# Sum-of-squares accumulation in the down-projection of the feed-forward phase: work shared between the Vector and Pool engines, with its own rotating scratch tile

A Trainium2 kernel in Tile, reviewed for correctness before it was run.

## The reference

~~~python
import jax, jax.numpy as jnp
from jax import lax
import numpy as np
D_MODEL = 1024
BATCH = 1
SEQ = 1024
DEPTH = 2
DEC_BATCH = 8
DEC_SEQ = 4
PAST_LEN = 2048
PAGE_SIZE = 128
N_HEADS = 16
N_KV_HEADS = 4
HEAD_DIM = 64
GROUP = N_HEADS // N_KV_HEADS
WINDOW = 128
BLOCK = WINDOW
D_RNN = D_MODEL
N_LRU_BLOCKS = 4
LRU_BLOCK = D_RNN // N_LRU_BLOCKS
CONV_WIDTH = 4
LRU_C = 8.0
D_FF = -(-8 * D_MODEL // (3 * 256)) * 256
N_ATTN_LAYERS = (DEPTH + 1) // 2
N_REC_LAYERS = DEPTH // 2
EPS = 1e-6
NEG_INF = -1e30
kernel_name = "hybrid_swa_sink_rglru_decoder_step"
def rms_norm(x, g):
    xf = x.astype(jnp.float32)
    y = xf * lax.rsqrt(jnp.mean(xf * xf, axis=-1, keepdims=True) + EPS)
    return (y * g.astype(jnp.float32)).astype(x.dtype)
def alibi_slopes():
    return 2.0 ** (-8.0 * jnp.arange(1, N_HEADS + 1, dtype=jnp.float32) / N_HEADS)
def qkv_proj(h, w_qkv):
    B, T, _ = h.shape
    qkv = h @ w_qkv
    q = qkv[..., :N_HEADS * HEAD_DIM].reshape(B, T, N_KV_HEADS, GROUP, HEAD_DIM)
    k = qkv[..., N_HEADS * HEAD_DIM:(N_HEADS + N_KV_HEADS) * HEAD_DIM].reshape(B, T, N_KV_HEADS, HEAD_DIM)
    v = qkv[..., (N_HEADS + N_KV_HEADS) * HEAD_DIM:].reshape(B, T, N_KV_HEADS, HEAD_DIM)
    return q, k, v
def sink_attend(q, k, v, dist, valid, sinks):
    s = jnp.einsum('...qkgd,...skd->...kgqs', q, k, preferred_element_type=jnp.float32) * (HEAD_DIM ** -0.5)
    slopes = alibi_slopes().reshape(N_KV_HEADS, GROUP, 1, 1)
    s = jnp.where(valid, s - slopes * dist.astype(jnp.float32), NEG_INF)
    sink = jnp.broadcast_to(sinks.astype(jnp.float32).reshape(N_KV_HEADS, GROUP, 1, 1), s.shape[:-1] + (1,))
    p = jax.nn.softmax(jnp.concatenate([s, sink], axis=-1), axis=-1)[..., :-1]
    return jnp.einsum('...kgqs,...skd->...qkgd', p.astype(v.dtype), v)
def swa_prompt(h, w_qkv, w_o, sinks):
    B, S, _ = h.shape
    nb = S // BLOCK
    q, k, v = qkv_proj(h, w_qkv)
    qb = q.reshape(B, nb, BLOCK, N_KV_HEADS, GROUP, HEAD_DIM)
    kb = k.reshape(B, nb, BLOCK, N_KV_HEADS, HEAD_DIM)
    vb = v.reshape(B, nb, BLOCK, N_KV_HEADS, HEAD_DIM)
    zk = jnp.zeros_like(kb[:, :1])
    kk = jnp.concatenate([jnp.concatenate([zk, kb[:, :-1]], axis=1), kb], axis=2)
    vv = jnp.concatenate([jnp.concatenate([zk, vb[:, :-1]], axis=1), vb], axis=2)
    qi = jnp.arange(BLOCK)[:, None]
    si = jnp.arange(2 * BLOCK)[None, :]
    dist = qi - si + BLOCK
    band = (dist >= 0) & (dist <= WINDOW)
    key_pos = jnp.arange(nb)[:, None, None] * BLOCK - BLOCK + si
    valid = (band[None] & (key_pos >= 0))[:, None, None]
    o = sink_attend(qb, kk, vv, dist, valid, sinks)
    y = o.reshape(B, S, N_HEADS * HEAD_DIM) @ w_o
    return y, k[:, S - WINDOW:], v[:, S - WINDOW:]
def swa_sample(h, cache_k, cache_v, w_qkv, w_o, sinks):
    B, T, _ = h.shape
    q, k, v = qkv_proj(h, w_qkv)
    kk = jnp.concatenate([cache_k.astype(k.dtype), k], axis=1)
    vv = jnp.concatenate([cache_v.astype(v.dtype), v], axis=1)
    qi = jnp.arange(T)[:, None]
    si = jnp.arange(WINDOW + T)[None, :]
    dist = qi - si + WINDOW
    valid = (dist >= 0) & (dist <= WINDOW)
    o = sink_attend(q, kk, vv, dist, valid, sinks)
    y = o.reshape(B, T, N_HEADS * HEAD_DIM) @ w_o
    return y, kk[:, T:], vv[:, T:]
def lru_combine(left, right):
    a1, b1 = left
    a2, b2 = right
    return a1 * a2, a2 * b1 + b2
def recurrent_block(h, conv_state, h0, w_in, conv_w, conv_b, w_rg, b_rg, w_ig, b_ig, lam, w_out):
    B, T, _ = h.shape
    gate, xb = jnp.split(h @ w_in, 2, axis=-1)
    xp = jnp.concatenate([conv_state.astype(xb.dtype), xb], axis=1)
    xc = sum((xp[:, j:j + T] * conv_w[j] for j in range(CONV_WIDTH)), conv_b)
    xr = xc.reshape(B, T, N_LRU_BLOCKS, LRU_BLOCK)
    r = jax.nn.sigmoid(jnp.einsum('btnc,ncd->btnd', xr, w_rg) + b_rg.reshape(N_LRU_BLOCKS, LRU_BLOCK)).reshape(B, T, D_RNN)
    i = jax.nn.sigmoid(jnp.einsum('btnc,ncd->btnd', xr, w_ig) + b_ig.reshape(N_LRU_BLOCKS, LRU_BLOCK)).reshape(B, T, D_RNN)
    log_a = -LRU_C * r.astype(jnp.float32) * jax.nn.softplus(-lam.astype(jnp.float32))
    a = jnp.exp(log_a)
    b = jnp.sqrt(-jnp.expm1(2.0 * log_a)) * (i * xc).astype(jnp.float32)
    b = b.at[:, 0].add(a[:, 0] * h0.astype(jnp.float32))
    _, hs = lax.associative_scan(lru_combine, (a, b), axis=1)
    y = (hs.astype(h.dtype) * jax.nn.gelu(gate)) @ w_out
    return y, xp[:, T:], hs[:, -1]
def swiglu(h, w_in, w_out):
    g, u = jnp.split(h @ w_in, 2, axis=-1)
    return (jax.nn.silu(g) * u) @ w_out
def setup_inputs(seed: int = 0) -> dict:
    key = jax.random.key(seed)
    ks = jax.random.split(key, 24)
    f32 = jnp.float32
    nrm = lambda k, shape, s: jax.random.normal(k, shape, f32) * s
    qkv_w = (N_HEADS + 2 * N_KV_HEADS) * HEAD_DIM
    u = jax.random.uniform(ks[20], (N_REC_LAYERS, D_RNN), f32, minval=0.9, maxval=0.999)
    a_base = u ** (1.0 / LRU_C)
    return {
        "x_prompt": nrm(ks[0], (BATCH, SEQ, D_MODEL), 1.0),
        "x_sample": nrm(ks[1], (DEC_BATCH, DEC_SEQ, D_MODEL), 1.0),
        "cache_k": nrm(ks[2], (N_ATTN_LAYERS, DEC_BATCH, WINDOW, N_KV_HEADS, HEAD_DIM), 1.0),
        "cache_v": nrm(ks[3], (N_ATTN_LAYERS, DEC_BATCH, WINDOW, N_KV_HEADS, HEAD_DIM), 1.0),
        "state_conv": nrm(ks[4], (N_REC_LAYERS, DEC_BATCH, CONV_WIDTH - 1, D_RNN), 1.0),
        "state_h": nrm(ks[5], (N_REC_LAYERS, DEC_BATCH, D_RNN), 0.5),
        "attn_norm": 1.0 + nrm(ks[6], (N_ATTN_LAYERS, D_MODEL), 0.02),
        "w_qkv": nrm(ks[7], (N_ATTN_LAYERS, D_MODEL, qkv_w), D_MODEL ** -0.5),
        "w_attn_out": nrm(ks[8], (N_ATTN_LAYERS, N_HEADS * HEAD_DIM, D_MODEL), (N_HEADS * HEAD_DIM) ** -0.5),
        "attn_sinks": nrm(ks[9], (N_ATTN_LAYERS, N_HEADS), 1.0),
        "rec_norm": 1.0 + nrm(ks[10], (N_REC_LAYERS, D_MODEL), 0.02),
        "w_rec_in": nrm(ks[11], (N_REC_LAYERS, D_MODEL, 2 * D_RNN), D_MODEL ** -0.5),
        "conv_w": nrm(ks[12], (N_REC_LAYERS, CONV_WIDTH, D_RNN), CONV_WIDTH ** -0.5),
        "conv_b": nrm(ks[13], (N_REC_LAYERS, D_RNN), 0.1),
        "w_rgate": nrm(ks[14], (N_REC_LAYERS, N_LRU_BLOCKS, LRU_BLOCK, LRU_BLOCK), LRU_BLOCK ** -0.5),
        "b_rgate": nrm(ks[15], (N_REC_LAYERS, D_RNN), 0.1),
        "w_igate": nrm(ks[16], (N_REC_LAYERS, N_LRU_BLOCKS, LRU_BLOCK, LRU_BLOCK), LRU_BLOCK ** -0.5),
        "b_igate": nrm(ks[17], (N_REC_LAYERS, D_RNN), 0.1),
        "lru_lambda": jnp.log(a_base) - jnp.log1p(-a_base),
        "w_rec_out": nrm(ks[18], (N_REC_LAYERS, D_RNN, D_MODEL), D_RNN ** -0.5),
        "ffn_norm": 1.0 + nrm(ks[19], (DEPTH, D_MODEL), 0.02),
        "w_ffn_in": nrm(ks[21], (DEPTH, D_MODEL, 2 * D_FF), D_MODEL ** -0.5),
        "w_ffn_out": nrm(ks[22], (DEPTH, D_FF, D_MODEL), D_FF ** -0.5),
        "final_norm": 1.0 + nrm(ks[23], (D_MODEL,), 0.02),
    }
def reference(x_prompt, x_sample, cache_k, cache_v, state_conv, state_h, attn_norm, w_qkv, w_attn_out, attn_sinks, rec_norm, w_rec_in, conv_w, conv_b, w_rgate, b_rgate, w_igate, b_igate, lru_lambda, w_rec_out, ffn_norm, w_ffn_in, w_ffn_out, final_norm):
    xp, xs = x_prompt, x_sample
    nk_p, nv_p, nk_s, nv_s = [], [], [], []
    nc_p, nh_p, nc_s, nh_s = [], [], [], []
    for layer in range(DEPTH):
        j = layer // 2
        if layer % 2 == 0:
            yp, kp, vp = swa_prompt(rms_norm(xp, attn_norm[j]), w_qkv[j], w_attn_out[j], attn_sinks[j])
            ys, ks_, vs_ = swa_sample(rms_norm(xs, attn_norm[j]), cache_k[j], cache_v[j], w_qkv[j], w_attn_out[j], attn_sinks[j])
            nk_p.append(kp); nv_p.append(vp); nk_s.append(ks_); nv_s.append(vs_)
        else:
            rec_w = (w_rec_in[j], conv_w[j], conv_b[j], w_rgate[j], b_rgate[j], w_igate[j], b_igate[j], lru_lambda[j], w_rec_out[j])
            zc = jnp.zeros((xp.shape[0], CONV_WIDTH - 1, D_RNN), xp.dtype)
            zh = jnp.zeros((xp.shape[0], D_RNN), jnp.float32)
            yp, cp, hp = recurrent_block(rms_norm(xp, rec_norm[j]), zc, zh, *rec_w)
            ys, cs, hs = recurrent_block(rms_norm(xs, rec_norm[j]), state_conv[j], state_h[j], *rec_w)
            nc_p.append(cp); nh_p.append(hp); nc_s.append(cs); nh_s.append(hs)
        xp = xp + yp
        xs = xs + ys
        xp = xp + swiglu(rms_norm(xp, ffn_norm[layer]), w_ffn_in[layer], w_ffn_out[layer])
        xs = xs + swiglu(rms_norm(xs, ffn_norm[layer]), w_ffn_in[layer], w_ffn_out[layer])
    y_prompt = rms_norm(xp, final_norm)
    y_sample = rms_norm(xs, final_norm)
    return (y_prompt, y_sample, jnp.stack(nk_p), jnp.stack(nv_p), jnp.stack(nk_s), jnp.stack(nv_s), jnp.stack(nc_p), jnp.stack(nh_p), jnp.stack(nc_s), jnp.stack(nh_s))
_drawn_inputs = setup_inputs
def setup_inputs(seed=0):
    import zlib
    import numpy as np
    out = dict(_drawn_inputs(seed))
    spreads = {}
    factors = {'attn_norm': 2.724,
     'rec_norm': 7.824,
     'b_rgate': 2.717,
     'ffn_norm': 2.865,
     'final_norm': 24.272,
     'b_igate': 4.093}
    for name, (base, spread) in spreads.items():
        noise = np.random.default_rng([zlib.crc32(name.encode()), seed]).standard_normal(out[name].shape)
        drawn = base * np.exp(spread * noise) if base else spread * noise
        out[name] = __import__('jax').numpy.asarray(drawn.astype(out[name].dtype))
    for name, factor in factors.items():
        out[name] = (out[name] * factor).astype(out[name].dtype)
    return out
~~~

## The kernel before

This version passed the check below.

Parts that the change does not touch are left out, as marked.

~~~python
from contextlib import ExitStack
import concourse.bass as bass
import concourse.tile as tile
from concourse import mybir
F32 = mybir.dt.float32
F32R = mybir.dt.float32r
AF = mybir.ActivationFunctionType
OP = mybir.AluOpType
PSUM = bass.MemoryType.PSUM
P = 128
D = 1024
KB = D // P
FF = 2816
NF = FF // P
HD = 64
NH = 16
NKV = 4
SEQ = 1024
NB = SEQ // P
DB, DS = 8, 4
NS = DB * DS
EPS = 1e-6
BIG = -1e33
OFF = [0, 384, 768]
WID = [384, 384, 288]
NT = 3
NV = 6
VW = 192
NRAW = 2
NSLOT = 18
MAN = {mybir.EngineType.PE, mybir.EngineType.SP}
WMAX = 384
WARM = 20
NP0 = 1
PRI = 60
NSH = 4
POOLED = [(), (5, 7), (2, 5)]
VEC = {}
_o = 0
for _n, _w in (("attn_norm", 8), ("ffn0", 8), ("rec_norm", 8), ("ffn1", 8), ("final", 8),
               ("cw0", 8), ("cw1", 8), ("cw2", 8), ("cw3", 8), ("cb", 8), ("brg", 8), ("big", 8),
               ("lam", 8), ("sc", 192), ("sh", 64)):
    VEC[_n] = _o
    _o += _w
NVEC = _o
GAP = None
QSC, DIST, SSINK = 0, 8, 264
NCONST = 264
class Slots:
# ... lines 50 to 55 left out
class Weight:
    def __init__(self, src, ext=False):
        self.src, self.ext, self.t, self.slot, self.raw = src, ext, None, None, None
    def prep(self, k, early=False):
        nc = k.nc
        ok = [s for s in k.wslots.free if self.ext or s[0] is k.gw]
        if not ok:
            return False
        self.slot = ok[0]
        k.wslots.free.remove(self.slot)
        raw = self.raw = k.gw.tile([P, 1024], F32, name=k.nm("raw"), tag="raw", bufs=NRAW)
        nc.sync.dma_start(raw, self.src)
        self.t = self.slot[0].tile([P, 2, 1024], F32R, name=k.nm("w"), tag=self.slot[1])
# ... lines 69 to 71 left out
        else:
            nc.vector.tensor_tensor(self.t[:, 1, :], raw, self.t[:, 0, :].bitcast(F32), OP.subtract)
        return True
    def free(self, k):
        k.wslots.put(self.slot)
class Sums:
    def __init__(self, pair):
        self.pair, self.t, self.slots = pair, None, None
    def prep(self, k):
        nc = k.nc
        if len(k.wslots.free) < 2:
            return False
        self.slots = [k.wslots.get(), k.wslots.get()]
        tt = nc.vector.tensor_tensor
        g, u = (w.raw for w in self.pair)
        c, d = self.t = [s[0].tile([P, 2, 1024], F32R, name=k.nm("w"), tag=s[1]) for s in self.slots]
# ... lines 88 to 95 left out
        tt(d[:, 1, :], g, d[:, 0, :].bitcast(F32), OP.subtract)
        return True
    def free(self, k):
        for s in self.slots:
            k.wslots.put(s)
class Part:
    def __init__(self):
        self.t, self.slot = None, None
    def fill(self, k, raw):
        nc, pin = k.nc, k.tc.keep_in_program_order if k.pinned else lambda x: x
        self.slot = k.wslots.get()
        self.t = self.slot[0].tile([P, 2, 1024], F32R, name=k.nm("w"), tag=self.slot[1])
        pin(nc.scalar.activation(self.t[:, 0, :], raw, AF.Copy))
        pin(nc.vector.tensor_tensor(self.t[:, 1, :], raw, self.t[:, 0, :].bitcast(F32), OP.subtract))
    def free(self, k):
        k.wslots.put(self.slot)
class Mixed:
    def __init__(self, src):
        self.src, self.w, self.s = src, Part(), Part()
    def load(self, k):
        self.raw = k.gw.tile([P, 1024], F32, name=k.nm("raw"), tag="raw", bufs=NRAW)
        k.nc.sync.dma_start(self.raw, self.src)
    def parts(self, k):
        self.w.fill(k, self.raw)
        a, b, c, d = (self.raw[:, i * 256:(i + 1) * 256] for i in range(4))
        tt = k.nc.gpsimd.tensor_tensor
        tt(d, c, d, OP.add)
        tt(c, a, c, OP.subtract)
# ... lines 124 to 135 left out
class Gate:
    def __init__(self):
        self.t, self.open = None, False
    def prep(self, k):
        return self.open
class Operand:
    def __init__(self, src, W, slots):
        self.src, self.W, self.slots, self.t, self.slot = src, W, slots, None, None
    def prep(self, k):
        ok = [x for x in self.slots if x[1].free]
        if not ok:
            return False
        self.pool, self.home = ok[0]
        self.slot = self.home.get()
        t = self.pool().tile([P, 2, 2, WMAX], F32, name=k.nm("o"), tag=self.slot)
        k.nc.sync.dma_start(t[:, :, :, :self.W], self.src())
        self.t = t.bitcast(F32R)
        return True
    def free(self, k):
        self.home.put(self.slot)
# ... lines 156 to 161 left out
def merge(main, *sides):
    out, pos = [], [0] * len(sides)
    n = max(len(main), 1)
    for i, it in enumerate(main):
        out.append(it)
        for k, s in enumerate(sides):
            to = len(s) * (i + 1) // n
            while pos[k] < to:
                pos[k] += 1
                if s[pos[k] - 1] is GAP and i < n - 1:
# ... lines 172 to 175 left out
def weave(main, rounds):
# ... lines 177 to 180 left out
    for i, (before, after) in enumerate(rounds):
        to = total * (i + 1) // n
        out += before
        while pos < len(main) and (done < to or i == n - 1 or not isinstance(main[pos], Item)):
            done += isinstance(main[pos], Item)
            out.append(main[pos])
# ... lines 187 to 189 left out
class Kern:
    def __init__(self, tc, I, O):
        self.tc, self.nc, self.I, self.O = tc, tc.nc, I, O
        self.uid = 0
    def nm(self, s):
        self.uid += 1
        return f"{s}_{self.uid}"
    def act_tile(self, shape, dt, name):
        s = self.slots.get()
        return self.gp.tile(shape, dt, name=self.nm(name), tag=s), s
    def freeall(self, xs):
        for x in xs:
            self.slots.put(x[1])
    def bank(self, kind="mm"):
        return self.psp.tile([P, 512], F32, name=self.nm(kind), tag=kind, bufs=self.psb[kind])
    def tmp(self, shape, tag, dt=F32, bufs=2):
        return self.tp.tile(shape, dt, name=self.nm(tag), tag=tag, bufs=bufs)
    def prep_next(self, early=True):
        assert self.todo.pop(0).prep(self, early)
    def early_lows(self):
        for i in range(2):
            w, raw = self.early[i]
            for h in range(2):
                c = slice(h * 512, h * 512 + 512)
                self.nc.gpsimd.tensor_tensor(w[:, 1, c], raw[:, c], w[:, 0, c].bitcast(F32), OP.subtract)
    def drive(self, items):
        need = [w for it in items if isinstance(it, Item) for w in it.order]
# ... lines 217 to 220 left out
        for it in items:
# ... lines 222 to 225 left out
            else:
# ... lines 227 to 235 left out
                if post:
                    post()
    def mm3(self, out, wh, wl, xh, xl, first, last, more=False):
        mm = lambda *a, **k: self.nc.tensor.matmul(*a, skip_group_check=more, **k)
        mm(out, wh, xh, start=first, stop=False)
        mm(out, wh, xl, start=False, stop=False)
        mm(out, wl, xh, start=False, stop=last)
    def proj(self, w, xs, W):
        ps = self.bank()
        for kb in range(KB):
            self.proj_part(ps, w, xs, W, kb)
        return ps
    def proj_item(self, w, xs, W, fin):
        box = []
        def part(t, h):
            if h == 0:
                box.append(self.bank())
            for kb in range(4 * h, 4 * h + 4):
                self.proj_part(box[0], t, xs(), W, kb)
            if h:
                return fin(box.pop())
        it = Item(lambda t: part(t, 0) or part(t, 1), [w])
        it.halves = [Item(lambda t: part(t, 0), [w], []), Item(lambda t: part(t, 1), [w])]
        return it
    def proj_part(self, ps, w, xs, W, kb):
        x = xs[kb // 2][0]
        c = kb % 2
        self.mm3(ps[:, :W], w[:, 0, kb * P:(kb + 1) * P], w[:, 1, kb * P:(kb + 1) * P],
                 x[:, c, 0, :W], x[:, c, 1, :W], kb == 0, kb == KB - 1)
    def xview(self, t, kb):
        return self.xt[t][kb // 4][0][:, kb % 4, :WID[t]]
    def split(self, hi, lo, src, scale=None):
        nc = self.nc
        if scale is None:
            nc.scalar.activation(hi, src, AF.Copy)
            nc.vector.tensor_tensor(lo, src, hi.bitcast(F32), OP.subtract)
        else:
            nc.scalar.activation(hi, src, AF.Copy, scale=scale)
            nc.vector.scalar_tensor_tensor(lo, src, scale, hi.bitcast(F32), op0=OP.mult, op1=OP.subtract)
    def square(self, t, kb):
        nc = self.nc
        W = WID[t]
        if t not in self.acc:
            self.acc[t] = self.gt.tile([P, WMAX], F32, name=self.nm("acc"), tag="acc", bufs=2)
            if W < WMAX:
                nc.gpsimd.memset(self.acc[t][:, W:WMAX], 0.0)
            nc.scalar.activation(self.acc[t][:, :W], self.xview(t, kb), AF.Square)
        else:
            sq = self.gt.tile([P, WMAX], F32, name=self.nm("sq"), tag="xs", bufs=2)
            nc.scalar.activation(sq[:, :W], self.xview(t, kb), AF.Square)
            nc.vector.tensor_tensor(self.acc[t][:, :W], self.acc[t][:, :W], sq[:, :W], OP.add)
    def rms(self, t):
        nc = self.nc
        mm = nc.tensor.matmul
        ps = self.bank()
        for b in range(3):
            mm(ps[:, WMAX + b:WMAX + b + 1], self.acc[t][:, b * P:(b + 1) * P], self.ones[:, 0:1], start=True, stop=True)
        del self.acc[t]
        col = self.gt.tile([P, 2, 3], F32, name=self.nm("rc"), tag="rc", bufs=2)
        with self.tc.high_priority(PRI):
            nc.vector.tensor_scalar(col[:, 0, :], ps[:, WMAX:WMAX + 3], 1.0 / D, EPS, op0=OP.mult, op1=OP.add)
            nc.gpsimd.tensor_tensor(col[:, 1, :], col[:, 0, :], self.mhalf, OP.pow)
        self.col[t] = col
    def spread(self, t, direct):
        nc = self.nc
        W = WID[t]
        mm = nc.tensor.matmul
        ps = self.bank()
        for b in range(3):
            o, n = b * P, min(P, W - b * P)
            mm(ps[:, o:o + n], self.col[t][:, 1, b:b + 1].to_broadcast([P, P]), self.ident[:, :n], start=True, stop=True)
        self.rp[t] = ps
        if direct:
            self.rs[t] = ps
            return
        rs = self.gt.tile([P, WMAX], F32, name=self.nm("rs"), tag="rs", bufs=2)
# ... lines 312 to 315 left out
    def norm_steps(self, t, gname, drop=False, direct=False):
        nc = self.nc
        W = WID[t]
# ... lines 319 to 324 left out
        def apply(kb):
            if kb == 0:
                self.xn[t] = []
            if kb % 2 == 0:
                self.xn[t].append(self.act_tile([P, 2, 2, WMAX], F32R, "xn"))
            o = self.xn[t][-1][0]
            x = self.xview(t, kb)
            y = x if aside else self.gt.tile([P, WMAX], F32, name=self.nm("xs"), tag="xs", bufs=2)[:, :W]
            nc.vector.scalar_tensor_tensor(y, x, self.gcol(gname, kb), self.rs[t][:, :W], op0=OP.mult, op1=OP.mult)
            self.split(o[:, kb % 2, 0, :W], o[:, kb % 2, 1, :W], y)
            if (drop or aside and t == 2) and kb % 4 == 3:
                self.freeall([self.xt[t][kb // 4]])
        return [GAP, start, GAP, lambda: self.spread(t, direct)] + [lambda kb=kb: apply(kb) for kb in range(KB)]
    def lead_norm(self, kb):
        if kb == 0:
            self.xn[0] = []
        if kb % 2 == 0:
            self.xn[0].append(self.act_tile([P, 2, 2, WMAX], F32R, "xn"))
        o = self.xn[0][-1][0]
        self.split(o[:, kb % 2, 0, :], o[:, kb % 2, 1, :], self.xview(0, kb), self.gcol("attn_norm", kb))
    def lead_square(self, kb):
        self.square(0, kb)
        if kb % 4 == 3:
            self.freeall([self.xt[0][kb // 4]])
    def load_x(self, t):
        self.xt[t] = [self.act_tile([P, 4, WMAX], F32, "x") for _ in range(2)]
        for kb in range(0, KB, 2):
            self.x_piece(t, kb, 2)
    def x_piece(self, t, kb, n):
        self.nc.sync.dma_start(self.xt[t][kb // 4][0][:, kb % 4:kb % 4 + n, :WID[t]], self.I[f"x{t}"][:, kb:kb + n, :])
    def first_norm(self, t):
        return [lambda: self.load_x(t)] + [lambda kb=kb: self.square(t, kb) for kb in range(KB)] + \
            self.norm_steps(t, "attn_norm", drop=True)
    def qkv_items(self, t):
        nc = self.nc
        W = WID[t]
        PW = 384 if t < 2 else 256
        nblk = PW // P
        def scaled(ps, g=1.0):
            y = self.gt.tile([P, WMAX], F32, name=self.nm("xs"), tag="xs", bufs=2)
# ... lines 365 to 382 left out
        def v_item(w0, w1, b):
# ... lines 384 to 386 left out
            for kb in range(KB):
# ... lines 388 to 393 left out
                mm = nc.tensor.matmul
                mm(ps[:n, :256], xh, wvh, start=kb == 0, stop=False)
                mm(ps[:n, :256], xh, wvl, start=False, stop=False)
                mm(ps[:n, :256], xl, wvh, start=False, stop=kb == KB - 1)
            if t == 0 and b == 0:
                self.rms(t)
            if t == 0 and b == 1:
                self.spread(t, False)
                for f in self.kposts:
                    f()
            def post():
                if b < nblk:
                    i = OFF[t] // P + b
                    src = ps
                    if t == 0:
                        src = self.gt.tile([P, WMAX], F32, name=self.nm("xs"), tag="xs", bufs=2)
# ... lines 410 to 420 left out
        def q_fin(ps, m):
            if m == 0:
                self.q[t] = []
            if m % 2 == 0:
                self.q[t].append(self.act_tile([P, 2, 2, WMAX], F32R, "q"))
            o = self.q[t][-1][0]
            if m == KB - 1:
                self.freeall(self.xn[t])
            def post():
                qsc = self.cst[:, QSC + m:QSC + m + 1]
# ... lines 431 to 447 left out
    def att_rounds(self, t):
# ... lines 449 to 452 left out
        def scores(u):
# ... lines 454 to 458 left out
            N = nk * P
# ... lines 460 to 477 left out
        def soft_(u):
            jobs, nk, i, p, hp = st[u]
            N = nk * P
# ... lines 481 to 498 left out
        def scale_(u):
            s, sm, nk, i = st[u]
            N = nk * P
            nc.vector.tensor_tensor(sm[:, 3, :], sm[:, 3, :], sm[:, 2, :], OP.add)
            nc.vector.reciprocal(sm[:, 4, :], sm[:, 3, :])
            for j in range(4):
                nc.gpsimd.tensor_scalar(s[:, j, :N], s[:, j, :N], sm[:, 4, j:j + 1], 1.0, op0=OP.mult, op1=OP.mult)
        def turn(u):
            s, sm, nk, i = st[u]
# ... lines 508 to 516 left out
        def values(u):
# ... lines 518 to 520 left out
            if b == 0:
                if pr == 0:
                    self.att[t] = []
                self.att[t].append(self.act_tile([P, 2, 2, WMAX], F32R, "att"))
            att = self.att[t][pr][0]
            po = self.bank()
# ... lines 527 to 535 left out
            if b == last:
                self.freeall([self.q[t][pr]])
        rounds = []
        n = len(units)
# ... lines 540 to 553 left out
    def sample_rounds(self, rounds, first):
        nc, tc = self.nc, self.tc
        mm = nc.tensor.matmul
        SK = 2 * P + 8
        st = {}
        self.vs8 = {}
        def load(bp):
            kv, a = self.act_tile([P, 2 * SK + 512], F32, "skv")
            kt = kv[:, :2 * SK].rearrange("p (a b) -> p a b", a=2)
            vv = kv[:, 2 * SK:].rearrange("p (a b) -> p a b", a=2)
# ... lines 564 to 569 left out
        def scores(bp):
            kt, vv, a = st[bp]
            ps = self.bank()
            for j in range(4):
                r = slice((j % 2) * 64, (j % 2) * 64 + 64)
                mm(ps[32 * j:32 * j + 32, :SK], self.qs[r, j // 2, bp, :, :], kt[r, j // 2, :], start=True, stop=True)
            s = self.tmp([P, SK], "ss", bufs=1)
            sm = self.tmp([P, 20], "sm", bufs=4)
# ... lines 578 to 627 left out
    def out_fin(self, ps, t, m, src, last=KB - 1):
        W = WID[t]
        if m == last:
            self.freeall([y for y in src[t] if y[1] is not None])
        def post():
            x = self.xview(t, m)
            with self.tc.high_priority(PRI):
                self.nc.vector.tensor_tensor(x, ps[:, :W], x, OP.add)
            self.square(t, m)
        return post
    def attn_phase(self):
        nc, tc = self.nc, self.tc
        st = ExitStack()
        def enter():
            pool = lambda n, **k: st.enter_context(tc.tile_pool(name=n, bufs=1, **k))
# ... lines 643 to 646 left out
            self.kT = [kv.tile([P, 2, SEQ], F32R, name=f"kT{p}") for p in range(2)]
            self.V = kv.tile([P, NV, 2, 2 * VW], F32R, name="V")
            nc.gpsimd.memset(self.V.rearrange("p n k (a b) -> p (n k a) b", a=2)[:, :, 64:128].bitcast(F32), 0.0)
            self.k32 = kv.tile([P, 2, P + NS], F32, name="k32")
            self.v32 = kv.tile([P, 256], F32, name="v32")
            self.vs32 = kv.tile([NS, 256], F32, name="vs32")
            self.sbias = kv.tile([P, 2 * P + 8], F32, name="sbias")
            self.qs = kv.tile([P, 2, 4, 4, 8], F32, name="qs")
            self.as32 = kv.tile([P, 2, 4, 4, 8], F32, name="as32")
            self.cst = kv.tile([P, NCONST], F32, name="cst")
            self.sink = kv.tile([P, NH], F32, name="sink")
            self.ssink = kv.tile([P, 1], F32, name="ssink")
# ... lines 659 to 668 left out
        def warm():
# ... lines 670 to 672 left out
            for i in range(WARM):
                nc.tensor.matmul(ps[:, 0:P], self.ones, self.ones, start=True, stop=True)
        def consts():
            nc.sync.dma_start(self.sbias, self.I["sbias"])
# ... lines 677 to 679 left out
        def lead():
            self.xt[0] = [self.act_tile([P, 4, WMAX], F32, "x") for _ in range(2)]
            nc.sync.dma_start(self.vec[:, :KB], self.I["vec"][:, :KB])
        f1 = self.first_norm(1)
        piece = [lambda kb=kb: self.x_piece(0, kb, 1) for kb in range(KB)]
        L = [enter, lead, warm, self.prep_next] + piece[:NP0] + [self.prep_next] + piece[NP0:]
        L += [lambda kb=kb: self.lead_norm(kb) for kb in range(KB)] + [self.early_lows]
        L += [lambda: self.prep_next(False), head] + [lambda kb=kb: self.lead_square(kb) for kb in range(KB)]
        L += merge(self.qkv_items(0), [consts] + f1)
        L += weave(merge(self.qkv_items(1), self.first_norm(2)), self.att_rounds(0))
# ... lines 690 to 695 left out
    def ffn_phase(self, l, before, after):
        nc, tc = self.nc, self.tc
        I = self.I
        st = ExitStack()
        hs = Slots([f"h{i}" for i in range(6)])
        T, HD_, OD = {}, {}, {}
        n0, n1 = after
        pools = [(lambda: self.hp, hs), (lambda: self.gp, self.slots)]
        NCH = (NF - 2) // 4
        KEEP = ("b11", "b21", "b22", "t1", "t2", "t3", "t4")
        NPL = 2
        tt = nc.vector.tensor_tensor
        def enter():
            pool = lambda n, **k: st.enter_context(tc.tile_pool(name=f"{n}{l}", bufs=1, **k))
# ... lines 710 to 713 left out
            for t in range(NT):
                HD_[t] = dp.tile([P, 2, 2, WID[t]], F32, name=self.nm("hd"), tag=f"hd{t}")
            for c in range(NCH):
                for i in KEEP:
                    OD[c, i] = dp.tile([P, 2, 2, WMAX], F32, name=self.nm("od"), tag=f"od{c}{i}")
                for i in range(2):
                    OD[c, i] = dp.tile([P, 2, 2, WID[2]], F32, name=self.nm("od"), tag=f"od{c}{i}")
            if l == 0:
                self.psp = self.late.enter_context(tc.tile_pool(name="ps", bufs=1, space=PSUM))
# ... lines 723 to 732 left out
        def keep(dst, src):
            W = src.shape[-1]
            T["n"] = T.get("n", 0) + 1
            hi = self.tmp([P, WMAX], "hi", bufs=1) if T["n"] % 2 else \
                self.gt.tile([P, WMAX], F32, name=self.nm("hi"), tag="xs", bufs=2)
# ... lines 738 to 742 left out
        def keep_pair(f, h0, h1):
            c, j, half = place(f)
            g = lambda tag: self.gt.tile([P, WMAX], F32, name=self.nm("t"), tag=tag, bufs=2)
            od = lambda i: OD[c, i][:, j]
            if half == 0:
                st1 = T["even"] = (g("acc"), h1)
                tt(st1[0], h1, h0, OP.subtract)
                keep(od("b11"), h0)
                return
            t1, b12 = T.pop("even")
            t2, t4 = g("rs"), g("acc")
            tt(t2, h1, t1, OP.subtract)
            tt(b12, h1, b12, OP.subtract)
# ... lines 756 to 758 left out
        def h_in(wg, wu, f, t, mid=(), last=False):
            W = WID[t]
# ... lines 761 to 764 left out
            if last:
                self.freeall(self.xn[t])
            def post():
                sg = self.tmp([P, WMAX], "sg")
# ... lines 769 to 773 left out
        def put(i, j, y):
            if j == 0:
                T[i] = []
            if j % 2 == 0:
                if i == 4:
                    T[i].append((self.act_tile([P, 2, 2, WMAX], F32R, "T"), self.slots))
                else:
                    s = hs.get()
                    T[i].append(((self.hp.tile([P, 2, 2, WMAX], F32R, name=self.nm("T"), tag=s), s), hs))
            o = T[i][-1][0][0]
            self.split(o[:, j % 2, 0, :], o[:, j % 2, 1, :], y)
        def sums(j):
            y11, y12, y21, y22 = (self.xview(t, kb) for t, kb in ((0, j), (1, j), (0, j + 4), (1, j + 4)))
            tt(y11, y12, y11, OP.subtract)
            put(1, j, y11)
            tt(y12, y22, y12, OP.subtract)
            put(3, j, y12)
            tt(y22, y22, y11, OP.subtract)
            put(2, j, y22)
            tt(y21, y21, y22, OP.subtract)
            put(4, j, y21)
            if j == 3:
                self.freeall(self.xt[0] + self.xt[1])
        def reload(i):
            for t in range(NT):
                if i == 0:
                    self.xt[t] = []
                self.xt[t].append(self.act_tile([P, 4, WMAX], F32, "x"))
                nc.sync.dma_start(self.xt[t][i][0][:, :, :WID[t]], self.xd[t][:, 4 * i:4 * i + 4, :])
        def seven(wg, wu, ws, f):
            wc, wd = ws
            B11, B21, B22 = self.xn[0][:2], self.xn[0][2:], self.xn[1][2:]
            Tx = {i: [x[0] for x in T[i]] for i in (1, 2, 3, 4)}
            def prod(ps, w, half, xs, first):
                for j in range(4):
                    x = xs[j // 2][0][:, j % 2]
                    c = slice(half * 512 + j * P, half * 512 + (j + 1) * P)
                    self.mm3(ps[:, :WMAX], w[:, 0, c], w[:, 1, c], x[:, 0, :], x[:, 1, :], first and j == 0, j == 3, not first)
            A, B, Dk = self.bank(), self.bank(), self.bank()
            p7, u2 = small(f"e{2 * (f % 2)}"), small(f"e{2 * (f % 2) + 1}")
            sg = self.tmp([P, WMAX], "sg")
            prod(A, wg, 0, B11, True)
            nc.scalar.activation(sg, A[:, :WMAX], AF.Copy)
            prod(Dk, wc, 0, Tx[3], True)
            nc.scalar.activation(p7, Dk[:, :WMAX], AF.Copy)
            prod(A, wd, 0, Tx[2], False)
            nc.scalar.activation(u2, A[:, :WMAX], AF.Copy)
            prod(B, wg, 1, B21, True)
            tt(sg, B[:, :WMAX], sg, OP.add)
            nc.scalar.activation(sg, sg, AF.Silu)
            prod(A, wc, 1, Tx[1], False)
            tt(p7, A[:, :WMAX], p7, OP.add)
            prod(Dk, wu, 1, Tx[4], False)
            tt(u2, Dk[:, :WMAX], u2, OP.add)
            prod(A, wd, 1, B22, False)
            if f == NF - 1:
                self.freeall(self.xn[0] + self.xn[1][2:])
                for i in (1, 2, 3, 4):
                    for x, s in T[i]:
                        s.put(x[1])
            def post():
                g1 = self.gt.tile([P, WMAX], F32, name=self.nm("xs"), tag="xs", bufs=2)
# ... lines 836 to 843 left out
        def h_out(w0, w1, h, t, steps):
            W = WID[t]
            ws = (w0, w1)
            for m in range(KB):
                ps = self.bank()
                for c in range(2):
                    self.mm3(ps[:, :W], ws[c][:, 0, m * P:(m + 1) * P], ws[c][:, 1, m * P:(m + 1) * P],
                             h[:, c, 0, :W], h[:, c, 1, :W], c == 0, c == 1)
                x = self.xview(t, m)
                with tc.high_priority(PRI):
                    tt(x, ps[:, :W], x, OP.add)
                if l == 1 or t < 2:
                    with tc.high_priority(PRI if t == 2 else 0):
                        self.square(t, m)
                for fn in steps.get(m, ()):
                    fn()
        def plain(w, hh, m):
            W = WID[2]
            ps = self.bank()
            for j in range(2):
                for half in range(2):
                    c = slice((m % 2 * 2 + half) * 256 + j * P, (m % 2 * 2 + half) * 256 + (j + 1) * P)
                    self.mm3(ps[:, :W], w[:, 0, c], w[:, 1, c], hh[j][:, half, 0, :W], hh[j][:, half, 1, :W],
                             j + half == 0, j + half == 2)
            add(2, m, ps)
        def unit(w, ws, o, mp, steps):
            b11, t3, b21, t2, h0, h1, t4, t1, b22 = o
            m0, m1 = 2 * mp, 2 * mp + 1
# ... lines 872 to 876 left out
            A, B, Dk = self.bank(), self.bank(), self.bank()
            prod(A, w, 0, b11, True)
            add(0, m0, A)
            prod(Dk, ws, 2, t3, True)
            add(1, m1, Dk)
            prod(B, w, 1, b21, True)
            add(0, m0, B)
            steps[0]()
            prod(A, ws, 0, t2, False)
            add(0, m1, A)
            steps[1]()
            plain(w, (h0, h1), m0)
            prod(Dk, w, 3, t4, False)
            add(0, m1, Dk)
            prod(A, ws, 3, t1, False)
            add(1, m1, A)
            plain(w, (h0, h1), m1)
            prod(A, ws, 1, b22, False)
            add(1, m0, A)
        def pair(f):
            return [Weight(I[f"wg{l}"][f], True), Weight(I[f"wu{l}"][f], True)]
        def ins(f, mid=((), (), ())):
            w = pair(f)
# ... lines 900 to 905 left out
        def second():
            O = [[Operand(lambda c=c, i=i: OD[c, i], WMAX if isinstance(i, str) else WID[2], pools)
                  for i in ("b11", "t3", "b21", "t2", 0, 1, "t4", "t1", "b22")] for c in range(NCH)]
            M = [Mixed(I[f"wz{l}"][c, mp]) for c in range(NCH) for mp in range(4)]
            n = len(M)
            M += [Whole(I[f"wd{l}"][k]) for k in range(2)]
            H = [Operand(lambda t=t: HD_[t], WID[t], pools) for t in range(NT)]
            gate = Gate()
            def do(u, what):
                if u < len(M):
                    getattr(M[u], what)(self)
            def fetch(c, i, j):
                for o in O[c][i:j]:
                    assert o.prep(self)
            def pin(on):
                self.pinned = on
            lead = [[lambda: reload(0), lambda: fetch(0, 0, 3)], [lambda: do(0, "load")],
                    [lambda: do(0, "parts"), lambda: do(0, "sums"), lambda: do(1, "load")],
                    [lambda: fetch(0, 3, 9), lambda: reload(1)], [lambda: do(1, "parts"), lambda: do(2, "load")],
                    [lambda: pin(True)], [lambda: pin(False)]]
            items = []
            for u in range(n):
                c, mp = divmod(u, 4)
                def s0(u=u, c=c, mp=mp):
                    if mp < 3 and c + 1 < NCH:
                        fetch(c + 1, 3 * mp, 3 * mp + 3)
                    if mp < 3 and c + 1 == NCH:
                        assert H[mp].prep(self)
                    do(u + 1, "sums")
                    do(u + 3, "load")
                    gate.open = u == n - 1
                st = (s0, lambda u=u: do(u + 2, "parts"))
                p = [M[u].w, M[u].s]
                items.append(Item(lambda a, b, *y, mp=mp, st=st: unit(a, b, y, mp, st), p + O[c],
                                  p + (O[c] if mp == 3 else []), [gate]))
            w = [x.w for x in M[n:]]
            steps = [{}, {2: n0[1:2], 5: n0[3:4]}, {1: n1[1:2], 4: n1[3:4]}]
            last = [Item(lambda a, b, h, t=t: h_out(a, b, h, t, steps[t]), w + [H[t]],
                         (w if t == 2 else []) + [H[t]], [gate]) for t in range(NT)]
            return lead, items, last
        L = [enter]
        a = ins(0, (before[1], (), ()))
        b = ins(1, (before[3], (), ()))
        s = [lambda j=j: sums(j) for j in range(4)]
        L += before[0] + [a[0]] + before[2] + [b[0]] + before[4] + s[:2] + [a[1]] + s[2:] + [b[1]]
        L += [lambda: self.freeall(self.xn[1][:2]), a[2], b[2]]
        lead, units, p = second()
        for f in range(NPL, NF - 2):
            L += blocks(f)
        y, z = blocks(NF - 2), blocks(NF - 1)
        z[0].mid = lead[3]
        L += lead[0] + [y[0]] + lead[1] + [y[1]] + lead[2] + [z[0]] + lead[4] + [z[1]] + lead[5]
        for i, x in enumerate(units):
            if l == 0 and i < DB:
                L.append(lambda b=i: self.caches(b))
            L.append(x)
        L += lead[6] + p[:2] + n0[4:] + [p[2]] + n1[4:]
        if l == 0:
            L += [lambda m=m: self.square(2, m) for m in range(KB)]
        return L, leave
    def rec_phase(self):
        nc, tc = self.nc, self.tc
        st = ExitStack()
        V_ = self.vec
        col = self.gcol
        Y, S = {0: [], 1: [], 2: []}, {}
        def enter():
            pool = lambda n, **k: st.enter_context(tc.tile_pool(name=n, bufs=1, **k))
            self.yp = pool("yR")
            self.tp = pool("tR")
            self.carry = self.yp.tile([P, KB, 3], F32, name="carry")
            self.hlast = self.yp.tile([P, KB], F32, name="hlast")
            self.ocv = self.yp.tile([P, KB, 9, 3], F32, name="ocv")
            self.ohs = self.yp.tile([P, KB, 9], F32, name="ohs")
# ... lines 980 to 987 left out
        def xb_item(w, t, m):
            W, PW = width(t)
# ... lines 990 to 995 left out
            def post():
# ... lines 997 to 1004 left out
                if t == 2:
# ... lines 1006 to 1008 left out
                    nc.vector.tensor_copy(sb[:, :, 3:7], bt(xb[:, 3 + PW:3 + W]))
                    xs = bt(x[:, PW:W])
                    for j in range(3):
                        nc.vector.scalar_tensor_tensor(xs, sb[:, :, j:j + 4], col(f"cw{j}", m), xs,
                                                       op0=OP.mult, op1=OP.add)
                    nc.vector.tensor_copy(self.ocv[:, m, 0, :], self.carry[:, m, :])
# ... lines 1015 to 1017 left out
        def gb_item(w, t, m):
            W, PW = width(t)
            ps = self.proj(w, self.xn[t], W)
            if m == KB - 1:
                self.freeall(self.xn[t])
            def post():
                g = self.tmp([P, WMAX], f"gl{par(t, m // 2)}{m % 2}", bufs=1)
# ... lines 1025 to 1027 left out
        def gates(wg, t, n):
            W, PW = width(t)
# ... lines 1030 to 1047 left out
        def decay(t, n):
            W, PW = width(t)
# ... lines 1050 to 1067 left out
        def scan(t, n):
            W, PW = width(t)
            u = S.pop((t, n))
            if t == 1:
                Y[t].append((self.yp.tile([P, 2, 2, WMAX], F32R, name=self.nm("y"), tag=f"y{n}"), None))
            else:
                Y[t].append(self.act_tile([P, 2, 2, WMAX], F32R, "y"))
            y = Y[t][n][0]
            for c in range(2):
# ... lines 1077 to 1098 left out
        def out(ts, m):
            return shared("wro", m, ts, lambda w, t, m: self.out_item(w, t, m, Y, (NSH - 1) % KB if t == 2 else KB - 1))
        def zipped(main, steps):
            steps = steps + [[]] * (len(main) - len(steps))
            return [x for i, it in enumerate(main) for x in [it] + steps[i]]
        norm2 = self.norm_steps(2, "rec_norm")
        L, pend = [enter], []
# ... lines 1106 to 1138 left out
    def softplus_cols(self, cp):
        nc = self.nc
        lam = self.vec[:, VEC["lam"]:VEC["lam"] + 8]
        T = [cp.tile([P, 8], F32, name=f"sp{i}") for i in range(4)]
# ... lines 1143 to 1157 left out
        self.cc = cp.tile([P, 8], F32, name="cc")
        self.nc_ = cp.tile([P, 8], F32, name="ncc")
        ts_(self.cc, T[3], -8.0, None, op0=OP.mult)
        ts_(self.nc_, T[3], 8.0, None, op0=OP.mult)
    def final_steps(self, t):
        nc = self.nc
        W = WID[t]
        def apply(kb):
            x = self.xview(t, kb)
            if kb in POOLED[t]:
                nc.gpsimd.tensor_tensor(x, x, self.rs[t][:, :W], OP.mult)
            else:
                nc.vector.scalar_tensor_tensor(x, x, self.gcol("final", kb), self.rp[t][:, :W], op0=OP.mult, op1=OP.mult)
# ... lines 1171 to 1174 left out
        def head():
            self.rms(t)
            for kb in POOLED[t]:
                x = self.xview(t, kb)
                nc.scalar.activation(x, x, AF.Copy, scale=self.gcol("final", kb))
        return [GAP, head, GAP, lambda: self.spread(t, False)] + [lambda kb=kb: apply(kb) for kb in range(KB)]
    def run(self):
        nc, tc = self.nc, self.tc
        with tc.tile_pool(name="const", bufs=1) as cp, tc.tile_pool(name="g", bufs=1) as self.gp, \
                tc.tile_pool(name="gw", bufs=1) as self.gw, tc.tile_pool(name="gt", bufs=1) as self.gt, \
                tc.manual_schedule(engines=MAN), ExitStack() as self.late:
            dp = self.late.enter_context(tc.tile_pool(name="xd", bufs=1, space=bass.MemoryType.DRAM))
            self.xd = [dp.tile([P, KB, WID[t]], F32, name=f"xd{t}") for t in range(NT)]
            self.slots = Slots([f"a{i}" for i in range(NSLOT)])
            self.wslots = Slots([(self.gw, f"w{i}") for i in range(3)])
            self.early = []
            self.pinned = False
            self.xt, self.xn, self.acc, self.rs, self.q, self.att, self.hl, self.rp, self.col = {}, {}, {}, {}, {}, {}, {}, {}, {}
            self.ones = cp.tile([P, P], F32, name="ones")
            self.vec = cp.tile([P, NVEC], F32, name="vec")
            self.mhalf = cp.tile([P, 3], F32, name="mhalf")
            nc.vector.memset(self.mhalf, -0.5)
            nc.vector.memset(self.ones, 1.0)
            self.ident = cp.tile([P, P], F32, name="ident")
            n2, n1, n3 = self.norm_steps(2, "ffn0"), self.norm_steps(1, "ffn1"), self.norm_steps(2, "ffn1")
            A, endA = self.attn_phase()
            F0, endF0 = self.ffn_phase(0, [[], n2[1:2], n2[3:], [], []],
                                       [self.norm_steps(0, "rec_norm"), self.norm_steps(1, "rec_norm")])
            R, endR = self.rec_phase()
            F1, endF1 = self.ffn_phase(1, [n1[1:2], n1[3:], [], n3[1:2], n3[3:]],
                                       [self.final_steps(0), self.final_steps(1)])
            self.drive(A + [endA] + F0 + [endF0, lambda: self.softplus_cols(cp)] + R + [endR] + F1 +
# ... lines 1207 to 1210 left out
def kernel(**inputs):
# ... lines 1212 to 1214 left out
    A = {k: np.asarray(v) for k, v in inputs.items()}
# ... lines 1216 to 1280 left out
    outs.update(nkpT=(2, P, P), nksT=(2, P, NS), nvp=(P, 256), nkc=(DB, P - DS, 256), nvs=(DB, P, 256),
                oconv=(P, KB, 9, 3), oh=(P, KB, 9))
    nc = bacc.Bacc("TRN2", target_bir_lowering=False, num_devices=1, dynamic_dma_scratch_size=1024)
    I = {k: nc.dram_tensor(f"in_{k}", v.shape, mybir.dt.from_np(v.dtype), kind="ExternalInput").ap() for k, v in arr.items()}
    O = {k: nc.dram_tensor(f"out_{k}", s, F32, kind="ExternalOutput").ap() for k, s in outs.items()}
# ... lines 1286 to 1288 left out
    R = {k: np.asarray(r[f"out_{k}"]) for k in outs}
# ... lines 1290 to 1298 left out
~~~

## The change

At the end of each feed-forward phase the squares needed by the next RMS norm pile up behind the residual adds on the Vector engine. The change sends chosen accumulation adds to the Pool engine, following a table indexed by layer, token tile and output block. The squared values go through four rotating quarters of one activation slot, so they no longer compete for the two `xs` buffers. The norm steps of the second token tile move one or two blocks later to give the accumulation time, and one pooled column of the final norm moves from block 5 to block 3.

~~~diff
--- before.py
+++ after.py
@@ -33,9 +33,10 @@
 WARM = 20
 NP0 = 1
 PRI = 60
 NSH = 4
-POOLED = [(), (5, 7), (2, 5)]
+POOLED = [(), (3, 7), (2, 5)]
+SQUARES = [["vggggggg", "vvvvvvvv"], ["vggggggg", "vvvvgggv", "vggggvvv"]]
 VEC = {}
 _o = 0
 for _n, _w in (("attn_norm", 8), ("ffn0", 8), ("rec_norm", 8), ("ffn1", 8), ("final", 8),
                ("cw0", 8), ("cw1", 8), ("cw2", 8), ("cw3", 8), ("cb", 8), ("brg", 8), ("big", 8),
@@ -271,20 +272,25 @@
             nc.vector.tensor_tensor(lo, src, hi.bitcast(F32), OP.subtract)
         else:
             nc.scalar.activation(hi, src, AF.Copy, scale=scale)
             nc.vector.scalar_tensor_tensor(lo, src, scale, hi.bitcast(F32), op0=OP.mult, op1=OP.subtract)
-    def square(self, t, kb):
+    def square(self, t, kb, to="v"):
         nc = self.nc
         W = WID[t]
         if t not in self.acc:
             self.acc[t] = self.gt.tile([P, WMAX], F32, name=self.nm("acc"), tag="acc", bufs=2)
             if W < WMAX:
                 nc.gpsimd.memset(self.acc[t][:, W:WMAX], 0.0)
             nc.scalar.activation(self.acc[t][:, :W], self.xview(t, kb), AF.Square)
         else:
-            sq = self.gt.tile([P, WMAX], F32, name=self.nm("sq"), tag="xs", bufs=2)
+            if self.ring:
+                sq = self.ring[0]
+                self.ring = self.ring[1:] + [sq]
+            else:
+                sq = self.gt.tile([P, WMAX], F32, name=self.nm("sq"), tag="xs", bufs=2)
             nc.scalar.activation(sq[:, :W], self.xview(t, kb), AF.Square)
-            nc.vector.tensor_tensor(self.acc[t][:, :W], self.acc[t][:, :W], sq[:, :W], OP.add)
+            e = nc.gpsimd if to == "g" else nc.vector
+            e.tensor_tensor(self.acc[t][:, :W], self.acc[t][:, :W], sq[:, :W], OP.add)
     def rms(self, t):
         nc = self.nc
         mm = nc.tensor.matmul
         ps = self.bank()
@@ -793,8 +799,14 @@
             tt(y21, y21, y22, OP.subtract)
             put(4, j, y21)
             if j == 3:
                 self.freeall(self.xt[0] + self.xt[1])
+        def ring():
+            T["ring"] = [self.act_tile([P, 4, WMAX], F32, "sq")]
+            self.ring = [T["ring"][0][0][:, k] for k in range(4)]
+        def unring():
+            self.ring = []
+            self.freeall(T["ring"])
         def reload(i):
             for t in range(NT):
                 if i == 0:
                     self.xt[t] = []
@@ -853,9 +865,9 @@
                 with tc.high_priority(PRI):
                     tt(x, ps[:, :W], x, OP.add)
                 if l == 1 or t < 2:
                     with tc.high_priority(PRI if t == 2 else 0):
-                        self.square(t, m)
+                        self.square(t, m, SQUARES[l][t][m])
                 for fn in steps.get(m, ()):
                     fn()
         def plain(w, hh, m):
             W = WID[2]
@@ -921,9 +933,9 @@
                 self.pinned = on
             lead = [[lambda: reload(0), lambda: fetch(0, 0, 3)], [lambda: do(0, "load")],
                     [lambda: do(0, "parts"), lambda: do(0, "sums"), lambda: do(1, "load")],
                     [lambda: fetch(0, 3, 9), lambda: reload(1)], [lambda: do(1, "parts"), lambda: do(2, "load")],
-                    [lambda: pin(True)], [lambda: pin(False)]]
+                    [lambda: pin(True)], [lambda: pin(False), ring]]
             items = []
             for u in range(n):
                 c, mp = divmod(u, 4)
                 def s0(u=u, c=c, mp=mp):
@@ -938,9 +950,9 @@
                 p = [M[u].w, M[u].s]
                 items.append(Item(lambda a, b, *y, mp=mp, st=st: unit(a, b, y, mp, st), p + O[c],
                                   p + (O[c] if mp == 3 else []), [gate]))
             w = [x.w for x in M[n:]]
-            steps = [{}, {2: n0[1:2], 5: n0[3:4]}, {1: n1[1:2], 4: n1[3:4]}]
+            steps = [{}, {2: n0[1:2], 5: n0[3:4]}, {2: n1[1:2], 5: n1[3:4]} if l else {3: n1[1:2], 6: n1[3:4]}]
             last = [Item(lambda a, b, h, t=t: h_out(a, b, h, t, steps[t]), w + [H[t]],
                          (w if t == 2 else []) + [H[t]], [gate]) for t in range(NT)]
             return lead, items, last
         L = [enter]
@@ -960,8 +972,9 @@
                 L.append(lambda b=i: self.caches(b))
             L.append(x)
         L += lead[6] + p[:2] + n0[4:] + [p[2]] + n1[4:]
         if l == 0:
+            L += [unring]
             L += [lambda m=m: self.square(2, m) for m in range(KB)]
         return L, leave
     def rec_phase(self):
         nc, tc = self.nc, self.tc
@@ -1188,8 +1201,9 @@
             self.slots = Slots([f"a{i}" for i in range(NSLOT)])
             self.wslots = Slots([(self.gw, f"w{i}") for i in range(3)])
             self.early = []
             self.pinned = False
+            self.ring = []
             self.xt, self.xn, self.acc, self.rs, self.q, self.att, self.hl, self.rp, self.col = {}, {}, {}, {}, {}, {}, {}, {}, {}
             self.ones = cp.tile([P, P], F32, name="ones")
             self.vec = cp.tile([P, NVEC], F32, name="vec")
             self.mhalf = cp.tile([P, 3], F32, name="mhalf")
~~~

## The check

The check is the build for the chip, then a run in the instruction-level simulator with its race detector on. The run must end, and the outputs must be finite and agree with the reference within bounds. The ways it can end:

A. it passes
B. a data race: two accesses to the same memory (SBUF, PSUM or DRAM) that nothing orders, a PSUM bank conflict among them
C. a semaphore race: a wait that different increments can meet, or an increment or clear that is not ordered with a wait and can change what the wait sees
D. deadlock or hang: instructions wait on each other for ever, whether the build finds the cycle, the simulator stops, or the run times out
E. NaN or inf turns up in an output or on the way
F. wrong values: finite, but they differ from the reference by more than the check allows
G. a read of memory that was never written or still holds another tile's data, or an access out of bounds
H. the build refuses the kernel: no space, an operand or instruction that the hardware rules do not allow, or a check of the builder such as low-precision accumulation
I. the chip stops the program with an error

## The review, before the run

**Slot supply.** This was checked first, because `ring()` takes one of the 18 `a` slots. It runs in `lead[6]`, after the last unit.
- During the units the peak is 6 `xt` tiles plus two chunks of 9 operands. That is 24 slots, exactly the 18 `a` plus 6 `h` slots.
- The last chunk fetches only the three `H` operands, and `O[c]` is freed at `mp == 3`. At `ring()`, at most 6 `xt` and 3 `H` remain in `a`.
- Suppose `O[4]` were not yet freed. Filling `a` would need all 12 remaining operands there, but operands try `hs` first, so `a` still has room.
- For layer 0, the later peak is 6 `xt` + 4 `xn[0]` + 4 `xn[1]` + 1 ring = 15, within 18. `unring` follows.
- In layer 1 the slot is never returned. `final_steps` works in place on `x` and takes no slot.

**Tile lifetime.** The ring tile is `[P, 4, WMAX]` F32, the same bytes as the `xn` tiles on those tags. Its slot's earlier tile has no reader issued after `ring()`. `unring` sets `self.ring = []` before the slot can be handed out again, so no later square holds a stale view. The layer-0 `square(2, m)` calls come after it and fall back to `xs`. Each `ffn_phase` call has its own `T`, and the key `"ring"` collides with no visible key.

**Ring reuse.** ScalarE writes quarter k and Vector or Pool reads it. The same quarter is rewritten four squares later. All four are views of one tile, so Tile sees the write-after-read and orders it. Each square writes `sq[:, :W]` and the add reads the same range, so nothing unwritten is read.

**Accumulator.** `acc[t]` is now updated by two engines in turn. Each add reads and writes `acc[t][:, :W]`, so each depends on the one before and Tile supplies the semaphores. Consecutive Pool adds are elementwise on the same partitions. The Trainium skill's GPSIMD Engine Reference warns only about reading partitions that another core wrote, which does not occur here. Both operands are in SBUF, so the ban on Pool touching PSUM is respected. The fp32 summation order is unchanged.

**`acc` tag, two buffers.** In layer 1, `acc[2]` needs `acc[0]` released. `rms(0)` runs at block 2 of tile 1, before tile 2 starts. The Pool `memset` of columns 288 to 383 waits for that release and nothing earlier waits for the memset, so there is no cycle.

**PE in program order.** The `rms` matmuls read `acc[t]`, which depends on earlier PE work and earlier DMAs, plus ScalarE, Vector and Pool. Moving `n1[1:2]` and `n1[3:4]` from blocks 1 and 4 to 2 and 5, or to 3 and 6, keeps rms before spread and both before `n1[4:]`. The spread bank is then held across fewer later `bank()` calls than before, so PSUM pressure does not rise.

**Tables.** Every `SQUARES` string has 8 characters. `SQUARES[0]` has two rows, and it is indexed only under `if l == 1 or t < 2`. The index is inside that branch, so layer 0 with `t == 2` never reaches it. Step keys 2, 3, 5 and 6 all lie below `KB`.

**POOLED.** Block 3 is scaled in place by `gcol("final", kb)` in `head`, then multiplied by `rs` on Pool in `apply`. Both sites read the same tuple. All squares of tile 1 have been issued by then, so `acc` sees unscaled values. Block 5 returns to the Vector form with `rp`. The output stores after `apply` are left out, but a store tied to block 5 is unlikely.

**Least trust.** The slot accounting around `ring()` and `n1[4:]` deserves the least trust, because `Slots` and the freeing order in `drive` are not shown. The counts leave at least three slots spare.

Chances: A 0.92, B 0.01, C 0.01, D 0.025, E 0.003, F 0.01, G 0.01, H 0.01, I 0.002.

Forecast: A

## The result

The version passed the check. It also gave the right result on a Trainium2 chip.

## An earlier try

An earlier version of this change gave wrong values:

~~~text
output 0 (1, 1024, 1024): relative error 9.149e-01 (under 2e-2 is asked for); farthest at (0, 995, 918): -337.4703674316406 for -118.16712188720703
output 1 (8, 4, 1024): relative error 3.576e-06 (under 2e-2 is asked for); farthest at (4, 3, 30): 9.592275619506836 for 9.592774391174316
output 2 (1, 1, 128, 4, 64): relative error 5.989e-07 (under 2e-2 is asked for); farthest at (0, 0, 60, 0, 53): -7.5776472091674805 for -7.577632427215576
output 3 (1, 1, 128, 4, 64): relative error 6.035e-07 (under 2e-2 is asked for); farthest at (0, 0, 90, 0, 59): -8.526494026184082 for -8.526508331298828
output 4 (1, 8, 128, 4, 64): relative error 1.929e-07 (under 2e-2 is asked for); farthest at (0, 5, 125, 2, 17): -7.968545436859131 for -7.968552589416504
output 5 (1, 8, 128, 4, 64): relative error 1.968e-07 (under 2e-2 is asked for); farthest at (0, 4, 126, 0, 20): 7.041292190551758 for 7.041282653808594
output 6 (1, 1, 3, 1024): relative error 3.480e-06 (under 2e-2 is asked for); farthest at (0, 0, 0, 853): -9.534409523010254 for -9.534307479858398
output 7 (1, 1, 1024): relative error 5.556e-06 (under 2e-2 is asked for); farthest at (0, 0, 659): 15.98470687866211 for 15.984517097473145
[cut]
~~~

From that version to this one:

~~~diff
--- before.py
+++ after.py
@@ -29,19 +29,19 @@
 NRAW = 2
 NSLOT = 18
 MAN = {mybir.EngineType.PE, mybir.EngineType.SP}
 WMAX = 384
 WARM = 20
 NP0 = 1
 PRI = 60
 NSH = 4
 POOLED = [(), (3, 7), (2, 5)]
-SQUARES = [["vggggggg", "vvvvvvvv"], ["vggggggg", "vvvvgggv", "vggggvvp"]]
+SQUARES = [["vggggggg", "vvvvvvvv"], ["vggggggg", "vvvvgggv", "vggggvvv"]]
 VEC = {}
 _o = 0
 for _n, _w in (("attn_norm", 8), ("ffn0", 8), ("rec_norm", 8), ("ffn1", 8), ("final", 8),
                ("cw0", 8), ("cw1", 8), ("cw2", 8), ("cw3", 8), ("cb", 8), ("brg", 8), ("big", 8),
                ("lam", 8), ("sc", 192), ("sh", 64)):
     VEC[_n] = _o
     _o += _w
 NVEC = _o
 GAP = None
@@ -281,39 +281,27 @@
             if W < WMAX:
                 nc.gpsimd.memset(self.acc[t][:, W:WMAX], 0.0)
             nc.scalar.activation(self.acc[t][:, :W], self.xview(t, kb), AF.Square)
         else:
             if self.ring:
                 sq = self.ring[0]
                 self.ring = self.ring[1:] + [sq]
             else:
                 sq = self.gt.tile([P, WMAX], F32, name=self.nm("sq"), tag="xs", bufs=2)
-            if to == "p":
-                if W < WMAX:
-                    nc.gpsimd.memset(sq[:, W:WMAX], 0.0)
-                nc.scalar.activation(sq[:, :W], self.xview(t, kb), AF.Square)
-                self.more[t] = sq
-                return
             nc.scalar.activation(sq[:, :W], self.xview(t, kb), AF.Square)
             e = nc.gpsimd if to == "g" else nc.vector
             e.tensor_tensor(self.acc[t][:, :W], self.acc[t][:, :W], sq[:, :W], OP.add)
     def rms(self, t):
         nc = self.nc
         mm = nc.tensor.matmul
         ps = self.bank()
         for b in range(3):
-            mm(ps[:, WMAX + b:WMAX + b + 1], self.acc[t][:, b * P:(b + 1) * P], self.ones[:, 0:1], start=True,
-               stop=t not in self.more, skip_group_check=t in self.more)
-        if t in self.more:
-            sq = self.more.pop(t)
-            for b in range(3):
-                mm(ps[:, WMAX + b:WMAX + b + 1], sq[:, b * P:(b + 1) * P], self.ones[:, 0:1], start=False, stop=True,
-                   skip_group_check=True)
+            mm(ps[:, WMAX + b:WMAX + b + 1], self.acc[t][:, b * P:(b + 1) * P], self.ones[:, 0:1], start=True, stop=True)
         del self.acc[t]
         col = self.gt.tile([P, 2, 3], F32, name=self.nm("rc"), tag="rc", bufs=2)
         with self.tc.high_priority(PRI):
             nc.vector.tensor_scalar(col[:, 0, :], ps[:, WMAX:WMAX + 3], 1.0 / D, EPS, op0=OP.mult, op1=OP.add)
             nc.gpsimd.tensor_tensor(col[:, 1, :], col[:, 0, :], self.mhalf, OP.pow)
         self.col[t] = col
     def spread(self, t, direct):
         nc = self.nc
         W = WID[t]
@@ -1208,19 +1196,19 @@
         with tc.tile_pool(name="const", bufs=1) as cp, tc.tile_pool(name="g", bufs=1) as self.gp, \
                 tc.tile_pool(name="gw", bufs=1) as self.gw, tc.tile_pool(name="gt", bufs=1) as self.gt, \
                 tc.manual_schedule(engines=MAN), ExitStack() as self.late:
             dp = self.late.enter_context(tc.tile_pool(name="xd", bufs=1, space=bass.MemoryType.DRAM))
             self.xd = [dp.tile([P, KB, WID[t]], F32, name=f"xd{t}") for t in range(NT)]
             self.slots = Slots([f"a{i}" for i in range(NSLOT)])
             self.wslots = Slots([(self.gw, f"w{i}") for i in range(3)])
             self.early = []
             self.pinned = False
-            self.ring, self.more = [], {}
+            self.ring = []
             self.xt, self.xn, self.acc, self.rs, self.q, self.att, self.hl, self.rp, self.col = {}, {}, {}, {}, {}, {}, {}, {}, {}
             self.ones = cp.tile([P, P], F32, name="ones")
             self.vec = cp.tile([P, NVEC], F32, name="vec")
             self.mhalf = cp.tile([P, 3], F32, name="mhalf")
             nc.vector.memset(self.mhalf, -0.5)
             nc.vector.memset(self.ones, 1.0)
             self.ident = cp.tile([P, P], F32, name="ident")
             n2, n1, n3 = self.norm_steps(2, "ffn0"), self.norm_steps(1, "ffn1"), self.norm_steps(2, "ffn1")
             A, endA = self.attn_phase()
~~~

## Why

**Accumulator shared by two engines.** `e.tensor_tensor(self.acc[t][:, :W], self.acc[t][:, :W], sq[:, :W], OP.add)` reads and writes the same range whichever engine `e` is. Each add therefore depends on the one before, and Tile supplies the semaphore across engines. The sum keeps its order. Separate partial sums per engine would have needed a final merge that this code does not have.

**Rotating scratch.** While the ring is live, each square after a token tile's first takes the head of `self.ring` and moves it to the back, so a quarter is rewritten four such squares later. The add that read it is a tracked reader. `unring` empties `self.ring` before it frees the slot, and the layer-0 `square(2, m)` calls come after it. Had those calls still found the old list, they would have written through views of a tile whose slot had been handed back (not run).

**Slot count.** `ring` stands in `lead[6]`, after the last unit. During the units, six `x` tiles and two chunks of nine operands can fill all 18 plus 6 slots, so a ring taken there could have found none (not run).

**Final norm.** In `final_steps`, `head` scales the pooled blocks in place, and all squares of that token tile are issued before it. The Pool multiply uses `self.rs[t]`, not the PSUM bank `self.rp[t]`, which Pool could not read.

**The matmuls in `rms`, where the earlier try failed.** Three matmuls write columns `WMAX + b` of one bank, each with `start=True, stop=True`. The Trainium skill's page "PSUM — Partial Sum Buffer" states that the flag that opens a group clears the written-bits of the whole bank in the quadrants written, but not the data. Each column here is complete after one matmul, so clearing its neighbours' bits is harmless.

The earlier try left the last square of tile 2 in layer 1 (`p`) in its ring quarter, outside `acc`. It added that quarter by a second set of matmuls with `start=False`, after all three `start=True` ones. By then the opening matmuls for `b = 1` and `b = 2` had cleared the bits of columns 0 and 1. Their second matmuls overwrote the sum of seven blocks with the square of one. Column 2 still had its bit, so it accumulated.

The numbers agree with this:
- Tile 2 starts at token 768 and holds 256 prompt columns, then 32 sample columns. Blocks 0 and 1 are prompt; block 2 is the samples. Output 0 was wrong and output 1 was right to 3.576e-06.
- Row 995 is column 227 of the tile, in block 1.
- With one block of eight in the sum, the normalised value grows by about √8 = 2.83. The reported pair, -337.47 for -118.17, gives 2.86.
- A quarter of the rows off by 1.83 times their right value gives, if the relative error is a ratio of root-sum-squares over the output, about 0.5 × 1.83 = 0.915, against 9.149e-01 reported.

`skip_group_check=True` was set on those matmuls, so the group check was passed over. The present version drops the `p` path.

The ring, the Pool adds, the shifted steps and the `POOLED` change were already in that try, and outputs 1 to 7 were right there. The present version differs from it only in the `p` path and passes, so the failure lay in that path.

**Not settled.** No run separates the ring from the Pool adds or from the new step positions. The spare slots were never tested, `Slots` and parts of `drive` are left out, and no timing is shown.

## On a chip

This version also gave the right result on a Trainium2 chip, as the stated result says; how many runs that was is not shown. The engines synchronise only through semaphores, so on the chip the handovers between Vector and Pool rest on those that Tile derives from the code's access patterns.

## The review in hindsight

The forecast was right. The deciding step was that each add reads and writes `acc[t][:, :W]`, "so each depends on the one before and Tile supplies the semaphores", together with placing `ring()` after the last unit and emptying the list in `unring`.

The review also closed two real traps by quoting the code: the two-row `SQUARES[0]`, indexed only under `if l == 1 or t < 2`, and the in-place scaling in `head`, which comes after the squares of its token tile.

One thin place: it gave "least trust" to slot accounting and checked the `rms` matmuls only for what they depend on and for their order. It did not say why three opening matmuls may share a bank. That code is unchanged and sound, but the earlier try shows it is a narrow spot for a change that adds matmuls to these sums. The step "Its slot's earlier tile has no reader issued after `ring()`" was asserted without naming that tile; Tile's release of a slot waits for all accessors of the earlier tile, so a late reader would come before the ring's first write unless that closed a cycle of waits.

## What to carry to other kernels

When a change adds a second matmul to each of several sums in different columns of the same PSUM bank and quadrants, check whether all the opening matmuls come first: each opening one clears the written-bits of the whole bank in its quadrants, so only the last-opened sum still accumulates. Finish each column before opening the next, or add the extra term on another engine before the matmul. Treat `skip_group_check=True` in such a change as a reason to trace the bits by hand. When an elementwise sum is split between engines under Tile, look for one accumulator that every add both reads and writes.
